# A change to a kernel

A Trainium2 kernel in raw Bass. Each change is traced through the code before it is run; then its result is given, and at the end why.

## The inputs

From the reference program:

~~~python
D_MODEL = 1024
BATCH = 1
SEQ = 256
DEPTH = 1
MEM_LEN = 256
EPS = 1e-6
M_HEADS = 4
M_DV = D_MODEL // 8
M_DQK = M_DV // 2
M_CONV = 4
M_CHUNK = 64
A_HEADS = 8
A_KV_HEADS = 2
A_DH = 64
WINDOW = 128
A_BLOCK = 128
X_HEADS = 4
X_DH = D_MODEL // X_HEADS
P_HEADS = 8
P_NKEYS = 128
P_EXPERTS = P_NKEYS * P_NKEYS
P_KEY_DIM = 128
P_TOPK = 16
P_TOKEN_BLOCK = 128
IN_SIZES = (M_HEADS * M_DQK, M_HEADS * M_DQK, M_HEADS * M_DV, M_HEADS * M_DV, M_HEADS, M_HEADS,
            A_HEADS * A_DH, A_KV_HEADS * A_DH, A_KV_HEADS * A_DH)
P_IN = sum(IN_SIZES)
MIX_WIDTH = M_HEADS * M_DV + A_HEADS * A_DH
DEPTH_2 = 2
SB_HEADS = 8
SB_HEAD_DIM = 64
SB_WIDTH = SB_HEADS * SB_HEAD_DIM
RET_HEADS = 4
RET_HEAD_DIM = 128
RET_WIDTH = RET_HEADS * RET_HEAD_DIM
EVEN_IN = 3 * SB_WIDTH + 4 * RET_WIDTH
GLA_HEADS = 4
GLA_DK = 128
GLA_DV = 256
GLA_K_WIDTH = GLA_HEADS * GLA_DK
GLA_V_WIDTH = GLA_HEADS * GLA_DV
GLA_GATE_RANK = 16
GLA_GATE_TAU = 16.0
D_FF = 2816
CONV_WIDTH = 3
def setup_inputs(seed=0):
    out = dict(first_inputs(seed))
    for name, value in second_inputs(seed + 1).items():
        if name != "x":
            out[name + "_2"] = value
    return out
def setup_inputs(seed=0):
    import zlib
    import numpy as np
    out = dict(_drawn_inputs(seed))
    spreads = {}
    factors = {'conv_b': 3.36,
     'b_igate': 64.0,
     'g_mhead': 4.32,
     'sinks': 2.995,
     'g_cross': 8.0,
     'g_mem': 8.0,
     'g_ffn': 31.894,
     'sb_q_gain_2': 8.0,
     'sb_k_gain_2': 8.0,
     'ret_out_gain_2': 4.913,
     'gla_b_alpha_2': 3.21,
     'gla_out_gain_2': 20.23,
     'ffn_conv_b_2': 8.0,
     'ffn_norm_g_2': 3.973}
    for name, (base, spread) in spreads.items():
        noise = np.random.default_rng([zlib.crc32(name.encode()), seed]).standard_normal(out[name].shape)
        drawn = base * np.exp(spread * noise) if base else spread * noise
        out[name] = __import__('jax').numpy.asarray(drawn.astype(out[name].dtype))
    for name, factor in factors.items():
        out[name] = (out[name] * factor).astype(out[name].dtype)
    return out
~~~

## The kernel

This version passes the check below. Parts that the changes do not touch are left out, as marked.

~~~python
from contextlib import ExitStack
import numpy as np
import concourse.bass as bass
from concourse import mybir
F32 = mybir.dt.float32
F32R = mybir.dt.float32r
U32 = mybir.dt.uint32
I32 = mybir.dt.int32
ALU = mybir.AluOpType
ACT = mybir.ActivationFunctionType
AX = mybir.AxisListType.X
P = 128
D = 1024
T = 256
TB = T // P
KD = D // P
EPS = 1e-6
RAW = 3
HIGH = 3
LOW = 2
SLOT = KD * 256
# ... lines 22 to 26 left out
UNIT = KD * P
# ... lines 28 to 36 left out
SLOT_OF = {}
# ... lines 38 to 40 left out
BEFORE = SLOT_OF["even"]
# ... lines 42 to 48 left out
N_COLS = _c
# ... lines 50 to 80 left out
for _i, _s in enumerate(_steps):
    ROUTE[_i // 2 if _i < 36 else 18 + (_i - 36) * 3 // 5].append(_s)
GATE_AT = [next(q for q in range(PAIRS) if (k, STEPS - 2) in ROUTE[q]) for k in range(4)]
def peer_turns():
    out = []
    for q in range(PAIRS):
# ... lines 87 to 93 stand in the diff
         + [("xq", 3), ("xscore", 4), ("xv", 2), ("xT", 4), ("xout", 4)] + residual_turns("res1", 3, "pq")
         + [("pq", 1), ("spread3", 1), ("pq", 2), ("keys", 4), ("pq", 4)] + peer_turns()
         + [("norm4", 4), ("even", 6), ("sbT", 4), ("even", 1), ("sbz0", 4), ("even", 3), ("sbR0", 4), ("retT", 4), ("sbz1", 4),
            ("even", 2), ("rscore", 4), ("sbR1", 4), ("rout", 4), ("even", 2), ("sbout", 1), ("rT", 2), ("sbout", 1)]
# ... lines 98 to 107 left out
TURN_OF = {}
_seen = {}
for _name, _n in TURNS:
    for _i in range(_n):
# ... lines 112 to 117 stand in the diff
    def __call__(self, ins, sem=None):
        sem = sem or self.own
        self.n[sem.name] = self.n.get(sem.name, 0) + 1
        ins.then_inc(sem, 1)
        self.eng.wait_ge(sem, self.n[sem.name])
def program(nc, t):
    with ExitStack() as ctx:
# ... lines 125 to 144 left out
        h = keep("h", TB, D)
        XH = keep.at
        xh = keep("xh", KD, T, dt=F32R)
        xl = keep("xl", KD, T, dt=F32R)
        cols = keep("cols", N_COLS)
# ... lines 150 to 152 left out
        raw = keep("raw", RAW, SLOT)
        HIGH_AT = keep.at
        whi = keep("whi", HIGH, SLOT, dt=F32R)
        wlo = keep("wlo", LOW, SLOT, dt=F32R)
        xs = keep("xs", D)
# ... lines 158 to 167 left out
        def col(name, i=0, n=1):
            return cols[:, COLS[name][0] + i:COLS[name][0] + i + n]
# ... lines 170 to 178 left out
        kxT = crossed("kxT", KD, T)
        vx = crossed("vx", TB, D)
        m1 = Area(crossed.at)
        memx = m1("memx", TB, D)
        qkpad = m1("qkpad", 4, T + 3)
        wT = Area(crossed.at)("wT", 8, 384)
        memh = m1("memh", KD, T, dt=F32R)
        meml = m1("meml", KD, T, dt=F32R)
# ... lines 187 to 191 left out
        aqT = m1("aqT", 4, T)
        akT = m1("akT", T)
        av = m1("av", TB, P)
# ... lines 195 to 202 left out
        xqT = Area(crossed.at)("xqT", KD, T)
# ... lines 204 to 223 left out
        nh1 = p3("nh1", KD, T, dt=F32R)
        nl1 = p3("nl1", KD, T, dt=F32R)
# ... lines 226 to 250 left out
        g_final = crossing("g_final", D)
# ... lines 252 to 259 left out
        nh2 = block2("nh2", KD, T, dt=F32R)
        nl2 = block2("nl2", KD, T, dt=F32R)
# ... lines 262 to 267 left out
        sq4 = e4("sq4", TB, D)
# ... lines 269 to 277 left out
        rs = sq4[:, :, :].rearrange("p b d -> p (b d)")[:, D:2 * D].rearrange("p (h b d) -> p h b d", h=4, b=2)
# ... lines 279 to 305 left out
        og = Area(ARENA2)("og", TB, D)
        normed = {0: (xh, xl), 1: (memh, meml), 2: (nh1, nl1), 3: (nh1, nl1), 4: (nh2, nl2), 5: (nh2, nl2), 6: (nh2, nl2), 7: (nh2, nl2)}
        gains = {0: "g_mix", 1: "g_mem", 2: "g_cross", 3: "g_ffn", 4: None, 5: "ffn0", 6: "mix1", 7: "ffn1"}
        def gain(n, k):
            return small[:, 312 + k:313 + k] if n == 4 else col(gains[n], k)
        block = ctx.enter_context(nc.Block())
        loaded = [sem(f"raw_loaded{s}") for s in range(RAW)]
        weights_used = sem("weights_used")
        params = sem("params_loaded")
        mem_loaded = sem("mem_loaded")
        S = sem
        def turn(stage, i):
            b, u = TURN_OF[stage, i]
            return ps[b], b, u
        @block.sync
        def _(sp):
            def weights(n):
# ... lines 323 to 338 stand in the diff
                    for i in range(2):
                        sp.wait_ge(S(f"aside{i}"), 16 * (PAIRS // 2))
                    sp.wait_ge(S("unit_used"), P + 2)
                    weights(BEFORE)
                if u < RAW_U:
                    sp.wait_ge(S("weights_split"), BEFORE - 2 + u // 2 + 1)
                else:
                    sp.wait_ge(S("unit_split"), u - RAW_U + 1)
                sp.dma_start(raw_u[:, u % RAW_U, :], t["experts"][u]).then_inc(S(f"unit_loaded{u % RAW_U}"), 16)
            for n in range(BEFORE + 1, N_SLOTS):
                if n < BEFORE + RAW:
                    sp.wait_ge(S("unit_split"), UNITS - RAW_U + 2 * (n - BEFORE))
                weights(n)
            for half in range(2):
                for tb in range(TB):
                    b, u = TURN_OF["res5", 2 * half + tb]
                    sp.wait_ge(bank_drained[b], u + 1)
                    cols_ = slice(half * 512, (half + 1) * 512)
                    sp.dma_start(t["out"][tb * P:(tb + 1) * P, cols_], h[:, tb, cols_]).then_inc(S("stored"), 16)
            sp.wait_ge(S("stored"), 2 * 16 * TB)
# ... lines 359 to 412 left out
        def _(pe):
            cur = {}
            def open_(stage, i):
                bank, b, u = turn(stage, i)
                if u:
                    pe.wait_ge(bank_drained[b], u)
                cur["b"] = b
                return bank
            def close(ins):
                ins.then_inc(bank_full[cur["b"]], 1)
# ... lines 423 to 426 left out
            def slot(name, i, width=256, k=KD):
                n = SLOT_OF[name] + i
                pe.wait_ge(S("weights_split"), n + 1)
                return [w.rearrange("p (k n) -> p k n", k=k) for w in (whi[:, n % HIGH, :], wlo[:, n % LOW, :])]
            def freeing(ins):
                if cur.pop("free", False):
                    ins.then_inc(weights_used, 1)
                return ins
# ... lines 435 to 447 left out
            def three(out, lhs, rhs, first, last, skip=False):
                freeing(pe.matmul(out, lhs[0], rhs[0], start=first, stop=False, skip_group_check=skip))
                pe.matmul(out, lhs[0], rhs[1], start=False, stop=False, skip_group_check=skip)
                return pe.matmul(out, lhs[1], rhs[0], start=False, stop=last, skip_group_check=skip)
            def rows_of(n, i, bank, outs, w, src):
                drained(f"norm{n}", i)
                for out, lhs, rhs in outs:
                    for k in (2 * i, 2 * i + 1):
                        mm = three(out, lhs(w, src, k), rhs(w, src, k), k == 0 and out is outs[0][0], k == KD - 1, True)
# ... lines 457 to 463 left out
            def product_T(out, w, c0, src):
                for k in range(KD):
                    mm = three(out, [p[:, k, c0:c0 + P] for p in w], [x[:, k, :] for x in src], k == 0, k == KD - 1)
                return mm
            def product(out, w, src, tb, ready={}):
                n = out.shape[-1]
                for k in range(KD):
                    for part in ready.get(k, ()):
                        drained(*part)
                    mm = three(out, [x[:, k, tb * P:(tb + 1) * P] for x in src], [p[:, k, 0:n] for p in w],
                               k == 0, k == KD - 1)
                return mm
            def free_slot():
                cur["free"] = True
            def chunk_T(stage, i, name, j, src):
                w = slot(name, j)
                bank = open_(stage, i)
                for c in range(2):
                    mm = product_T(bank[:, c * T:(c + 1) * T], w, c * P, src)
                close(mm)
                free_slot()
            def chunk(stage, i, name, j, src, ready={}):
                w = slot(name, j)
                bank = open_(stage, i)
                for tb in range(TB):
                    mm = product(bank[:, tb * T:(tb + 1) * T], w, src, tb, ready if tb == 0 else {})
                close(mm)
# ... lines 491 to 498 stand in the diff
                if i < 3:
                    pe.wait_ge(S("first_low"), i + 1)
                    w = [x.rearrange("p (k n) -> p k n", k=KD) for x in (whi[:, 0, :], wlo[:, 0, :])]
                else:
                    w = slot("in", 0)
# ... lines 504 to 512 stand in the diff
            bank = open_("w_av", 0)
            for tb in range(TB):
                mm = product(bank[:, tb * P:(tb + 1) * P], w, xn, tb)
            close(mm)
            free_slot()
            drained("w_aq", 0, 1)
            drained("w_gk", 0)
            def head_q(hd, tb):
                o = HALF * (hd // 4)
                return aqT[o:o + HALF, hd % 4, tb * P:(tb + 1) * P], akT[o:o + HALF, :]
            def window_scores(g):
                bank = open_("wscore", g)
# ... lines 525 to 535 left out
            chunk("w_v", 0, "in", 6, xn)
            pe.wait_ge(S("gates_ready"), 2)
            bank = open_("mcols", 0)
# ... lines 539 to 554 left out
            chunk("w_v", 1, "in", 7, xn)
            chunk("w_o", 0, "in", 8, xn)
# ... lines 557 to 563 left out
            chunk("w_o", 1, "in", 9, xn)
# ... lines 565 to 567 left out
            chunk_T("xk", 0, "xk", 0, mem)
            pe.wait_ge(S("mlstm_weights"), 1)
            pe.wait_ge(S("mlstm_ones"), 1)
            drained("w_v", 0, 1)
# ... lines 572 to 579 left out
            chunk_T("xk", 1, "xk", 1, mem)
# ... lines 581 to 588 left out
            chunk_T("xk", 2, "xk", 2, mem)
            drained("w_av", 0)
            drained("wT", *range(8))
            for g in range(2):
                bank = open_("wout", g)
                for c in range(2):
                    for kv in range(2):
# ... lines 596 to 598 left out
                        pe.matmul(out, av[:, 0, o:o + HALF], wT[:, hd, 0:T], start=True, stop=False)
                        mm = pe.matmul(out[:, P:T], av[:, 1, o:o + HALF], wT[:, hd, T:T + P], start=False, stop=True)
                close(mm)
            chunk_T("xk", 3, "xk", 3, mem)
# ... lines 603 to 611 left out
            def residual(stage, name, n, first, slot_of, outs, ready={}, between=None, opening=None):
                for i in range(4):
                    if i == 0 and opening:
                        opening()
                    else:
                        chunk(stage, i, name, i, xn, ready if i == 0 else {})
# ... lines 618 to 624 left out
                w = slot(*slot_of)
                bank = open_(first, 0)
                of = cur["b"]
# ... lines 628 to 633 left out
                cur["b"] = of
                close(mm)
                free_slot()
            residual("res0", "out", 2, "xq", ("xq", 0), outs_T, between=lambda: chunk("xv", 1, "xv_b", 0, mem))
            for i in range(1, 4):
                chunk_T("xq", i, "xq", i, normed[2])
# ... lines 640 to 681 left out
            for part in range(2):
                for i in range(max(1, 4 * part), 4 * part + 4):
                    chunk_T("pq", i, "pq", i, normed[3])
# ... lines 685 to 692 left out
            def unit_done(ins, u):
                if 0 < u < UNITS - 1:
                    ins.then_inc(S("unit_used"), 1)
# ... lines 696 to 716 left out
            for q in range(PAIRS):
# ... lines 718 to 726 left out
                of = cur["b"]
# ... lines 728 to 738 left out
            banks, of = [], []
# ... lines 740 to 874 left out
            def ffn(layer, res):
# ... lines 876 to 879 left out
                banks, of = [], []
# ... lines 881 to 883 left out
                for i in range(11):
                    w = slot(f"down{layer}", i, D, 2)
                    pe.wait_ge(S("ffn_gated"), 22 * layer + 2 * i + 2)
                    for half in range(2):
                        for tb in range(TB):
# ... lines 889 to 892 left out
                            for k in range(2):
                                kk = 2 * i + k
                                mm = three(banks[2 * half + tb][:, :], [x[:, kk, tb * P:(tb + 1) * P] for x in (gh, gl)],
                                           [p[:, k, half * 512:(half + 1) * 512] for p in w], kk == 0, kk == 21)
                            if i == 10:
                                cur["b"] = of[2 * half + tb]
                                close(mm)
                    free_slot()
            ffn(0, "res3")
            w_ga = slot("odd", 0)
            ga = open_("ga", 0)
            of_ga = cur["b"]
# ... lines 905 to 908 left out
            w = slot("odd", 1)
            bank = open_("odd", 0)
            of = cur["b"]
# ... lines 912 to 916 left out
            cur["b"] = of_ga
            close(mm)
            free_slot()
            for i in range(2, 4):
                mm = rows_of(6, i, bank, outs_N(bank), w, normed[6])
            cur["b"] = of
            close(mm)
            free_slot()
            def odd(i, between=None):
                w = slot("odd", 1 + i)
                bank = open_("odd", i)
                of = cur["b"]
# ... lines 929 to 932 left out
                cur["b"] = of
                close(mm)
                free_slot()
            def scaled_heads():
                for tb in range(TB):
                    for q, src in enumerate((qg, kg)):
# ... lines 939 to 952 left out
            for tb in range(TB):
                for q, m in enumerate(("tri64", "blk64")):
# ... lines 955 to 1001 left out
            def first_of_res4():
                w = slot("odd_out", 0)
                bank = open_("res4", 0)
                of = cur["b"]
                def part(half, tb):
                    for k in range(4 * half, 4 * half + 4):
                        mm = three(bank[:, tb * T:(tb + 1) * T], [x[:, k, tb * P:(tb + 1) * P] for x in xn], [p[:, k, :] for p in w],
                                   k == 0 and tb == 0, k == KD - 1, True)
# ... lines 1010 to 1018 left out
                cur["b"] = of
                close(mm)
                free_slot()
# ... lines 1022 to 1026 left out
        def _(act):
            a = Steps(act, S("scalar_done"))
            A = nc.scalar.activation
            def full(stage, i):
                bank, b, u = turn(stage, i)
                act.wait_ge(bank_full[b], u + 1)
                return bank
            def drain(ins, stage, i):
                _, b, u = turn(stage, i)
                ins.then_inc(bank_drained[b], 1)
                act.wait_ge(bank_drained[b], u + 1)
# ... lines 1038 to 1041 left out
            def squares(x, tb, piece, pieces):
                w = D // pieces
                place = slice(piece * w, (piece + 1) * w)
                a(A(xs[:, place], x[:, tb, place], ACT.Square, accum_out=small[:, 4 * tb + piece:4 * tb + piece + 1]),
                  S("squares"))
# ... lines 1047 to 1049 left out
            def split_hi(n):
                act.wait_ge(loaded[n % RAW], 16 * (n // RAW + 1))
                if n >= HIGH:
                    act.wait_ge(weights_used, n - HIGH + 1)
                a(A(whi[:, n % HIGH, :], raw[:, n % RAW, :], ACT.Copy), S("weights_hi"))
            def point(m):
                if m + 2 < N_SLOTS and not BEFORE <= m + 2 < BEFORE + 2:
                    split_hi(m + 2)
            def norm_hi(n, i):
                bank = full(f"norm{n}", i)
                for c in range(2):
                    k = 2 * i + c
                    a(A(normed[n][0][:, k, :], bank[:, c * T:(c + 1) * T], ACT.Copy, scale=gain(n, k)),
                      S("norm_high") if c else None)
            def rooted(n):
                act.wait_ge(S("rooted"), BEHIND.index(n) + 1)
            def by_token(dst, bank, func, stage, i, n=T, r=root):
                for tb in range(TB):
                    ins = A(dst(tb), bank[:, tb * n:(tb + 1) * n], func, scale=r[:, tb:tb + 1])
                    if tb == 0:
                        a(ins)
                drain(ins, stage, i)
            def mix_hi(stage, i, c, tok):
# ... lines 1073 to 1091 stand in the diff
            for tb in range(TB):
                squares(memx, tb, 0, 1)
# ... lines 1094 to 1116 stand in the diff
                    j = 8 * tb + hd
                    at, n = (hd * P, P) if tb == 0 else (1024 + hd * T, T)
                    a(A(wS[:, at:at + n], wS[:, at:at + n], ACT.Exp, scale=HALF ** -0.5, bias=small[:, 128 + j:129 + j],
                        accum_out=small[:, 144 + j:145 + j]))
# ... lines 1121 to 1125 left out
            a(A(mE[:, :, :], mE[:, :, :], ACT.Exp, scale=-1.0), S("mlstm_exp"))
            a(A(small[:, 80:88], mcol[:, 8:16], ACT.Exp, scale=-1.0), S("mlstm_exp"))
            values(1)
            split_hi(10)
            window_exps(1, range(3))
            def output_gates(i):
                bank = full("w_o", i)
                by_token(lambda tb: mo[:, tb, i * T:(i + 1) * T], bank, ACT.Copy, "w_o", i)
            output_gates(0)
            split_hi(11)
# ... lines 1136 to 1138 left out
            split_hi(12)
            a(A(mo[:, :, :], mo[:, :, :], ACT.Sigmoid), S("output_gated"))
            for hd in range(4):
                bank = full("mout", hd)
                drain(A(mnum[:, hd, :, :], bank[:, 0:2 * (P + 1)].rearrange("p (b d) -> p b d", b=2), ACT.Copy), "mout", hd)
            split_hi(13)
            for hd in range(8):
                bank = full("wT", hd)
                drain(A(wT[:, hd, :], bank[:, 0:384], ACT.Copy), "wT", hd)
            split_hi(14)
# ... lines 1149 to 1152 left out
            split_hi(15)
            for tb in range(TB):
                mix_hi("hmT", tb, 0, tb)
            split_hi(16)
            def memory_values(i):
                bank = full("xv", i)
                by_token(lambda tb: vx[:, tb, i * T:(i + 1) * T], bank, ACT.Copy, "xv", i, r=mem_root)
# ... lines 1160 to 1164 left out
            def residual(stage, name, n, between=None):
                def squares_of(i):
                    drained(stage, i)
                    for tb in range(TB):
                        squares(h, tb, i, 4)
                for i in range(4):
                    point(SLOT_OF[name] + i)
                    if i:
                        squares_of(i - 1)
                        norm_hi(n, i - 1)
# ... lines 1175 to 1178 left out
                norm_hi(n, 3)
# ... lines 1180 to 1184 left out
            for i in range(4):
                point(SLOT_OF["xq"] + i)
                bank = full("xq", i)
                drain(A(xqT[:, 2 * i:2 * i + 2, :], bank[:, :].rearrange("p (c t) -> p c t", c=2), ACT.Copy), "xq", i)
            for tb in range(TB):
                act.wait_ge(S("cross_max"), tb + 1)
                for g in range(2):
                    bank = full("xscore", 2 * g + tb)
                    for c in range(2):
                        j = 4 * tb + 2 * g + c
                        ins = A(xP[:, tb, 2 * g + c, :], bank[:, c * T:(c + 1) * T], ACT.Exp, scale=cross_root[:, tb:tb + 1],
                                bias=small[:, 208 + j:209 + j], accum_out=small[:, 216 + j:217 + j])
                        if c == 0:
                            a(ins)
                    drain(ins, "xscore", 2 * g + tb)
# ... lines 1200 to 1202 left out
            for hd in range(4):
                bank = full("xT", hd)
                drain(A(xT[:, hd, :, :], bank[:, :].rearrange("p (k t) -> p k t", k=2), ACT.Copy), "xT", hd)
# ... lines 1206 to 1209 left out
            def keys_out(k):
                part, tb, g = k // 4, k // 2 % 2, 2 * (k // 4) + k % 2
                bank = full("keys", k)
                drain(A((ks0, ks1)[tb][:, 4 * g:4 * g + 4, :], bank[:, :].rearrange("p (c t) -> p c t", c=4), ACT.Copy, scale=root[:, tb:tb + 1]),
                      "keys", k)
            for i in range(8):
                point(SLOT_OF["pq"] + i)
                bank = full("pq", i)
                drain(A(pqT[:, 2 * i:2 * i + 2, :], bank[:, :].rearrange("p (c t) -> p c t", c=2), ACT.Copy), "pq", i)
                if i in (3, 4, 5):
                    for j in {3: (0, 1), 4: (2,), 5: (3,)}[i]:
                        act.wait_ge(S("xn_made"), j + 1)
                        a(A(xh[:, 2 * j:2 * j + 2, :], tmp[:, j % 2, :].rearrange("p (c t) -> p c t", c=2), ACT.Copy), S("xn_high"))
                if i == 3:
                    rooted(3)
                    for k in range(4):
                        keys_out(k)
            def unit_hi(u):
# ... lines 1228 to 1230 left out
                a(A(hi_u[:, u % HIGH_U, :], raw_u[:, u % RAW_U, :], ACT.Copy), S("unit_high"))
            def spread_out(g):
                bank = full("G", g)
                tb, at = GROUP * g // P, GROUP * g % P
                drain(A(spread_g[:, tb, :, at:at + GROUP], bank[:, :].rearrange("p (t i) -> p i t", t=GROUP), ACT.Copy),
# ... lines 1236 to 1240 left out
            def coef_high(q):
# ... lines 1242 to 1244 left out
                a(A(by_block(pair_halves(q)[0]), spread_g[:, :, 2 * q:2 * q + 2, :], ACT.Copy), S("coef_high"))
            for q in range(PAIRS):
# ... lines 1247 to 1256 left out
                if q in SPREAD_AT:
                    tb = SPREAD_AT.index(q)
                    bank = full("sel", tb)
                    drain(A(sel_T[:, :, tb * P:(tb + 1) * P], bank[:, 0:3 * P].rearrange("p (c t) -> p c t", c=3), ACT.Copy),
# ... lines 1261 to 1270 left out
            for q in range(PAIRS):
                for k in range(2):
# ... lines 1273 to 1276 left out
                    if k == 0 and q + 2 == PAIRS:
                        split_hi(BEFORE)
            def even(n):
                split_hi(BEFORE + n)
            def even_out(i):
                bank = full("even", i)
                dst = ev[EVEN[i // 2]]
                by_token(lambda tb: dst[:, tb, (i % 2) * T:(i % 2 + 1) * T], bank, ACT.Silu if i in (10, 11) else ACT.Copy, "even", i)
            for i in range(4):
                norm_hi(4, i)
# ... lines 1287 to 1294 left out
            for tb in range(TB):
                act.wait_ge(S("block1_done"), tb + 1)
                squares(h, tb, 0, 1)
            roots(4)
            even(4)
            rooted(4)
# ... lines 1301 to 1311 left out
            for k in range(4):
                bank = full("sbT", k)
                dst = (sbqT, sbkT)[k % 2][:, :, (k // 2) * P:(k // 2 + 1) * P]
                drain(A(dst, bank[:, :].rearrange("p (c t) -> p c t", c=4), ACT.Copy, scale=small[:, 240 + k % 2:241 + k % 2]),
# ... lines 1316 to 1318 left out
            def softplus(grp, n):
# ... lines 1320 to 1322 left out
                a(A(sbA[:, :, :], sbA[:, :, :], ACT.Exp, scale=-1.0))
# ... lines 1324 to 1335 left out
            for k in range(4):
                bank = full("retT", k)
                dst = (rqT, rkT)[k % 2][:, :, (k // 2) * P:(k // 2 + 1) * P]
                drain(A(dst, bank[:, :].rearrange("p (c t) -> p c t", c=4), ACT.Copy), "retT", k)
# ... lines 1340 to 1357 left out
            def ffn(layer):
                up = f"up{layer}"
                point(SLOT_OF[up])
                for m in range(22):
# ... lines 1362 to 1365 left out
                    a(A(u_raw[:, s, :], bank[:, 0:T], ACT.Copy), S("u_copied"))
# ... lines 1367 to 1371 left out
                    if m:
                        drained(up, m - 1)
                        a(A(gh[:, m - 1, :], gated[:, (m - 1) % 2, :], ACT.Copy), S("gated_high"))
                drained(up, 21)
                a(A(gh[:, 21, :], gated[:, 1, :], ACT.Copy), S("gated_high"))
# ... lines 1377 to 1380 left out
            for tb in range(TB):
                drained("res3", tb)
                squares(h, tb, 0, 2)
            for i in range(4):
                norm_hi(6, i)
            point(SLOT_OF["odd"])
            for tb in range(TB):
                drained("res3", 2 + tb)
                squares(h, tb, 1, 2)
            roots(6)
            def odd_hi(i):
                split_hi(SLOT_OF["odd"] + 1 + i)
            def odd_drain(i):
                bank = full("odd", i)
                by_token(lambda tb: ov[i // 2][:, tb, (i % 2) * T:(i % 2 + 1) * T], bank, ACT.Silu if i >= 8 else ACT.Copy, "odd", i)
            odd_hi(2)
            rooted(6)
# ... lines 1398 to 1401 left out
            a(A(la[:, :, :], la[:, :, :], ACT.Exp, scale=-1.0))
# ... lines 1403 to 1407 left out
            for tb in range(TB):
                bank = full("cum", 2 * tb)
                a(A(lb[:, tb, :], bank[:, :], ACT.Copy))
                a(A(eA[:, tb, :], bank[:, :], ACT.Exp))
                drain(A(eB[:, tb, :], bank[:, :], ACT.Exp, scale=-1.0), "cum", 2 * tb)
# ... lines 1413 to 1421 left out
            for tb in range(TB):
                for q in range(2):
                    bank = full("glaT", 2 * tb + q)
                    dst = (qgT, kgT)[q][:, :, tb * P:(tb + 1) * P]
                    drain(A(dst, bank[:, :].rearrange("p (c t) -> p c t", c=4), ACT.Copy), "glaT", 2 * tb + q)
            odd_hi(7)
            for hd in range(4):
                odd_drain(5 + hd)
                odd_hi(8 + hd)
                for tb in range(TB):
                    bank = full("gout", 2 * hd + tb)
                    drain(A(og[:, tb, hd * T:(hd + 1) * T], bank[:, 0:T], ACT.Copy), "gout", 2 * hd + tb)
# ... lines 1434 to 1447 left out
        def _(dve):
            v = Steps(dve, S("vector_done"))
            V = nc.vector
            def full(stage, i):
                bank, b, u = turn(stage, i)
                dve.wait_ge(bank_full[b], u + 1)
                return bank
            def drain(ins, stage, i):
                _, b, u = turn(stage, i)
                ins.then_inc(bank_drained[b], 1)
                dve.wait_ge(bank_drained[b], u + 1)
            def drained(stage, *which):
                for i in which:
                    _, b, u = turn(stage, i)
# ... lines 1462 to 1472 stand in the diff
                if n == 4:
                    v(V.tensor_tensor(root, root, small[:, 20:22], ALU.mult))
                if n == 2:
                    v(V.tensor_scalar(cross_root, root, T ** -0.5, None, ALU.mult))
                signal("rooted" if n in BEHIND else "mem_rooted")
                if n in SPREADS:
                    for tb in range(TB):
                        v(V.tensor_scalar(diag[:, tb, :], ident, r[:, tb:tb + 1], None, ALU.mult), S("diag_made"))
            def take_spread(n, dst):
                drain(V.tensor_copy(dst[:, :], full(f"spread{n}", 0)[:, 0:T]), f"spread{n}", 0)
            def norm_lo(n, i):
                dve.wait_ge(S("norm_high"), 4 * n + i + 1)
                bank = full(f"norm{n}", i)
                for c in range(2):
                    k = 2 * i + c
                    ins = V.scalar_tensor_tensor(out=normed[n][1][:, k, :], in0=bank[:, c * T:(c + 1) * T], scalar=gain(n, k),
                                                 in1=normed[n][0][:, k, :].bitcast(F32), op0=ALU.mult, op1=ALU.subtract)
                    if c == 0:
                        v(ins)
                drain(ins, f"norm{n}", i)
            def by_spread(dst, bank, stage, i, r=spread):
                drain(V.tensor_tensor(dst, bank[:, :].rearrange("p (c t) -> p c t", c=2),
                                      r[:, :].unsqueeze(1).to_broadcast([P, 2, T]), ALU.mult), stage, i)
            def split_lo(n):
                dve.wait_ge(S("weights_hi"), n + 1)
                if n >= LOW:
                    dve.wait_ge(weights_used, n - LOW + 1)
                v(V.tensor_tensor(wlo[:, n % LOW, :], raw[:, n % RAW, :], whi[:, n % HIGH, :].bitcast(F32), ALU.subtract),
                  S("weights_split"))
            def point(m):
                if m + 1 < N_SLOTS and m + 1 != BEFORE:
                    split_lo(m + 1)
# ... lines 1505 to 1509 left out
            def mix_lo(stage, i, c, tok):
                dve.wait_ge(S("high_made"), order.index((stage, i)) + 1)
                at = (slice(c, c + (2 if tok is None else 4)), slice(0, T) if tok is None else slice(tok * P, (tok + 1) * P))
                drain(V.tensor_tensor(xl[:, at[0], at[1]], turn(stage, i)[0][:, :].rearrange("p (c t) -> p c t", c=2 if tok is None else 4),
                                      xh[:, at[0], at[1]].bitcast(F32), ALU.subtract), stage, i)
            def add_residual(stage, name, n, between=None):
                for i in range(4):
# ... lines 1517 to 1520 left out
                    if i:
                        norm_lo(n, i - 1)
                if between:
                    between()
                norm_lo(n, 3)
# ... lines 1526 to 1529 left out
                        piece = h[:, tb, half * 512:(half + 1) * 512]
                        drain(V.tensor_tensor(piece, bank[:, :], piece, ALU.add), stage, 2 * half + tb)
            v(V.memset(qkpad[:, :, 0:3], 0.0), S("conv_pad"))
            v(V.memset(mv[:, :, :, P:P + 1], 1.0), S("mlstm_ones"))
# ... lines 1534 to 1551 stand in the diff
                by_spread(qkpad[:, 2 * b:2 * b + 2, 3:T + 3], full("w_qk", b), "w_qk", b)
            inv_root(1)
            def conv(c):
                for j in range(4):
                    src, w = qkpad[:, c, j:j + T], col("conv_w", 4 * c + j)
                    if j == 0:
                        v(V.tensor_scalar(qkT[:, c, :], src, w, col("conv_b", c), ALU.mult, ALU.add))
                    else:
                        v(V.scalar_tensor_tensor(out=qkT[:, c, :], in0=src, scalar=w, in1=qkT[:, c, :],
                                                 op0=ALU.mult, op1=ALU.add), S("conv_sum") if j == 3 else None)
            conv(0)
            split_lo(4)
            v(V.memset(gates[0:4, 0, :], 1.0))
            bank = full("w_gk", 0)
            v(V.tensor_tensor(gates[0:4, 3, :], bank[32:36, 0:T], spread[32:36, :], ALU.mult))
            v(V.tensor_scalar(gates[0:4, 3, :], gates[0:4, 3, :], col("b_f")[0:4, :], None, ALU.add))
            v(V.scalar_tensor_tensor(out=gates[0:4, 2, :], in0=gates[0:4, 3, :], scalar=-1.0, in1=gates[0:4, 3, :],
                                     op0=ALU.mult, op1=ALU.max), S("forget_abs"))
            v(V.tensor_tensor(gates[0:4, 1, :], bank[0:4, 0:T], spread[0:4, :], ALU.mult))
# ... lines 1571 to 1579 stand in the diff
            v(V.tensor_tensor(gates[0:4, 5, :], gates[0:4, 1, :], gates[0:4, 4, :], ALU.subtract))
# ... lines 1581 to 1590 stand in the diff
                nh, w = (4, P) if g < 2 else (2, T)
                mask = (cst("band")[:, P:T] if g < 2 else cst("band")).unsqueeze(1).to_broadcast([P, nh, w])
                drain(V.tensor_tensor(wS[:, g * 512:(g + 1) * 512].rearrange("p (h k) -> p h k", h=nh),
# ... lines 1594 to 1602 stand in the diff
            sink = row("sinks").unsqueeze(1).to_broadcast([P, 2, 8])
            m = small[:, 128:144].rearrange("p (b h) -> p b h", b=2)
            s = small[:, 160:176].rearrange("p (b h) -> p b h", b=2)
            v(V.scalar_tensor_tensor(out=m, in0=m, scalar=HALF ** -0.5, in1=sink, op0=ALU.mult, op1=ALU.max))
            v(V.tensor_tensor(s, sink, m, ALU.subtract))
            v(V.tensor_scalar(m, m, -1.0, None, ALU.mult), S("window_max"))
            bank = full("mcols", 0)
            drain(V.tensor_copy(mcol, bank[:, 0:16]), "mcols", 0)
            def key_maxima(g):
                bank = full("mrow", g)
                for c in range(2):
                    hd = 2 * g + c
                    v(V.tensor_scalar(mE[:, hd, 0:T], bank[:, c * T:(c + 1) * T], mcol[:, hd:hd + 1], 0.0,
                                      ALU.subtract, ALU.max))
                    last = V.tensor_scalar(mE[:, hd, T:T + P], bank[:, c * T + P:(c + 1) * T], mcol[:, 4 + hd:5 + hd], 0.0,
                                           ALU.subtract, ALU.max)
                    if c == 0:
# ... lines 1620 to 1626 stand in the diff
            split_lo(9)
            norm_lo(1, 2)
            norm_lo(1, 3)
            split_lo(10)
# ... lines 1631 to 1643 left out
            split_lo(11)
# ... lines 1645 to 1651 left out
            def memory_keys(i):
                by_spread(kxT[:, 2 * i:2 * i + 2, :], full("xk", i), "xk", i, mem_spread)
            window_normalized(0)
            split_lo(12)
# ... lines 1656 to 1672 left out
            split_lo(13)
# ... lines 1674 to 1678 left out
            split_lo(14)
# ... lines 1680 to 1687 left out
            split_lo(15)
# ... lines 1689 to 1691 left out
            def between():
                point(SLOT_OF["xv_b"])
                inv_root(2)
# ... lines 1695 to 1719 left out
            def normed_x_low(j):
                dve.wait_ge(S("xn_high"), j + 1)
                v(V.tensor_tensor(xl[:, 2 * j:2 * j + 2, :], tmp[:, j % 2, :].rearrange("p (c t) -> p c t", c=2),
                                  xh[:, 2 * j:2 * j + 2, :].bitcast(F32), ALU.subtract), S("xn_split"))
# ... lines 1724 to 1742 left out
            def pick(tb, part, s_, which):
                hs = slice(4 * part, 4 * part + 4)
# ... lines 1745 to 1747 left out
                for hd in range(4 * part, 4 * part + 4):
                    if which == 0:
                        last = V.tensor_tensor(onehot[:, hd, :, :], posf[:, s_, hd, :].unsqueeze(2).to_broadcast([P, 16, 16]),
                                               io.unsqueeze(1).to_broadcast([P, 16, 16]), ALU.is_equal)
                    else:
                        last = V.tensor_tensor(onehot[:, hd, :, :], onehot[:, hd, :, :],
                                               i16f[:, 2 * hd + s_, :].unsqueeze(1).to_broadcast([P, 16, 16]), ALU.mult)
                v(last)
            def route(k, step):
                tb, part = k // 2, k % 2
                hs = slice(4 * part, 4 * part + 4)
# ... lines 1759 to 1762 left out
                elif step == 1:
                    places(0, tb, part, 0)
                elif step == 2:
                    strike(0, tb, part)
                elif step == 3:
                    best8(0, tb, part, 1)
                elif step == 4:
                    places(0, tb, part, 1)
                elif step == 5:
                    for hd in range(4 * part, 4 * part + 4):
                        last = V.tensor_tensor(cand[:, hd, :].rearrange("p (a b) -> p a b", a=16),
# ... lines 1774 to 1776 left out
                elif step == 6:
                    best8(1, tb, part, 0)
                elif step == 7:
                    places(1, tb, part, 0)
                elif step == 8:
                    strike(1, tb, part)
                    best8(1, tb, part, 1)
                elif step == 9:
                    places(1, tb, part, 1)
                elif step == 10:
                    lists_ = slice(8 * part, 8 * part + 8)
# ... lines 1788 to 1791 left out
                elif step < 17:
                    pick(tb, part, (step - 11) // 3, (step - 11) % 3)
                elif step == 17:
                    v(V.tensor_tensor(gt, top[:, hs, :], top[:, hs, 0:1].to_broadcast([P, 4, 16]), ALU.subtract), S("gate_diff"))
                elif step == 18:
# ... lines 1797 to 1875 left out
            for half in range(2):
                for tb in range(TB):
                    bank = full("peer", 2 * half + tb)
                    piece = h[:, tb, half * 512:(half + 1) * 512]
                    ins = V.tensor_tensor(piece, bank[:, :], piece, ALU.add)
                    drain(ins, "peer", 2 * half + tb)
# ... lines 1882 to 1982 left out
            for hd in range(4):
                for tb in range(TB):
                    at = 288 + 2 * hd + tb
                    ins = V.scalar_tensor_tensor(out=sq4[:, tb, hd * P:(hd + 1) * P], in0=turn("rout", hd)[0][:, tb * P:(tb + 1) * P],
# ... lines 1987 to 1990 left out
                drain(ins, "rout", hd)
# ... lines 1992 to 2067 left out
            for tb in range(TB):
                drained("cum", 2 * tb)
                bank = full("cum", 2 * tb + 1)
                drain(V.tensor_tensor(cumt[:, tb, :], bank[:, :], lb[:, tb, :], ALU.subtract), "cum", 2 * tb + 1)
# ... lines 2072 to 2166 left out
def pack(inp):
# ... lines 2168 to 2198 left out
    cols = np.zeros((P, N_COLS), np.float32)
# ... lines 2200 to 2238 left out
~~~

## The check

Each version is built for the chip and then run in the instruction-level simulator with its race detector on. The run must end, and the outputs must be finite and agree with the reference within bounds. A version can fail by a data race, a semaphore race, a deadlock, NaN or inf, wrong values, a read of memory that it has not written, or a refusal by the build. The simulator fills memory that was never written with NaN and refuses most reads of bytes that still belong to an earlier tile. The race detector takes semaphore waits and drains, with what follows from them, as order. Queue order serves between TensorE's matmuls and transposes, except in the row-tile case below; on another engine it does not order a compute instruction's write after an earlier compute instruction's read, whatever the distance. It also counts as data races, when nothing orders them, two engines on one PSUM bank and 32-partition quadrant, reads included; two matmuls from different row tiles of one tiling mode into one bank and quadrant; and two Pool instructions in which different Q7 cores both read or both write the same 16 partitions, the cores being counted from each operand's start partition. A wait on an engine's compute instruction covers its earlier compute instructions. Most reads of SBUF or PSUM bytes last written under another tensor's name are refused, padding included.

## Change 1, to the kernel above

~~~diff
--- before.py
+++ after.py
@@ -87,7 +87,7 @@
         out += [("sel", 1)] * (q in SPREAD_AT) + [("A", 1)] + [("keys", 4)] * (q == 0)
         out += [("G", len(groups_of(q)))] if groups_of(q) else []
     return out + [("peer", 4)]
-TURNS = ([("norm0", 4), ("w_qk", 2), ("spread0", 1), ("w_gk", 1), ("w_aq", 2), ("w_av", 1), ("wscore", 6), ("w_v", 1), ("mcols", 1),
+TURNS = ([("norm0", 4), ("w_qk", 2), ("w_gk", 1), ("spread0", 1), ("w_aq", 2), ("w_av", 1), ("wscore", 6), ("w_v", 1), ("mcols", 1),
           ("mrow", 2), ("norm1", 4), ("w_v", 1), ("w_o", 1), ("mscore", 4), ("w_o", 1), ("spread1", 1), ("xk", 1), ("mout", 4),
           ("xk", 1), ("wT", 8), ("xk", 1), ("wout", 2), ("xk", 1), ("hmT", 2), ("xv", 1)]
          + [("res0", 2), ("norm2", 1), ("res0", 1), ("norm2", 1), ("res0", 1), ("norm2", 1), ("xv", 1), ("norm2", 1), ("xq", 1)]
@@ -112,6 +112,8 @@
         _c = len(TURN_OF)
         TURN_OF[_name, _seen.get(_name, 0)] = (_c % 8, _c // 8)
         _seen[_name] = _seen.get(_name, 0) + 1
+X_PARTS = [slice(0, T), slice(T, 2 * T), slice(2 * T, D)]
+QUARTERS = [slice(i * SLOT // 4, (i + 1) * SLOT // 4) for i in range(4)]
 class Steps:
     def __init__(self, eng, own):
         self.eng, self.own, self.n = eng, own, {}
@@ -323,16 +325,17 @@
                 if RAW <= n < BEFORE or n >= BEFORE + RAW:
                     sp.wait_ge(S("weights_split"), n - RAW + 1)
                 sp.dma_start(raw[:, n % RAW, :], t["weights"][n]).then_inc(loaded[n % RAW], 16)
-            sp.dma_start(h[:, :, :], t["x"].rearrange("(b p) d -> p b d", p=P)).then_inc(S("x_loaded"), 16)
             sp.dma_start(kept[:, :], t["const"][:, 0:N_KEPT]).then_inc(S("ident_loaded"), 16)
-            sp.dma_start(cols[:, :], t["cols"]).then_inc(params, 16)
-            weights(0)
+            for i, place in enumerate(X_PARTS):
+                sp.dma_start(h[:, :, place], t["x"][:, place].rearrange("(b p) d -> p b d", p=P)).then_inc(S(f"x_loaded{i}"), 16)
+            sp.dma_start(raw[:, 0, SLOT // 2:], t["weights"][0][:, SLOT // 2:]).then_inc(loaded[0], 16)
             weights(1)
             weights(2)
+            weights(3)
             sp.dma_start(memx[:, :, :], t["mem"].rearrange("(b p) d -> p b d", p=P)).then_inc(mem_loaded, 16)
             sp.dma_start(const[:, :], t["const"][:, N_KEPT:]).then_inc(S("const_loaded"), 16)
             sp.dma_start(rows[:, :], t["rows"][0:N_ROWS].partition_broadcast(P)).then_inc(S("rows_loaded"), 16)
-            for n in range(3, BEFORE):
+            for n in range(4, BEFORE):
                 weights(n)
             for u in range(UNITS):
                 if u == UNITS - 4:
@@ -491,8 +494,9 @@
                 free_slot()
             xn = (xh, xl)
             pe.wait_ge(S("ident_loaded"), 16)
-            pe.wait_ge(S("x_loaded"), 16)
             for i in range(4):
+                if i < 3:
+                    pe.wait_ge(S(f"x_loaded{i}"), 16)
                 norm_T(0, h, i)
             bank = open_("w_qk", 0)
             for i in range(4):
@@ -504,9 +508,28 @@
                 mm = rows_of(0, i, bank, outs_T(bank), w, xn)
             close(mm)
             free_slot()
-            chunk_T("w_qk", 1, "in", 1, xn)
+            bank = open_("w_qk", 1)
+            for half in range(2):
+                if half == 0:
+                    pe.wait_ge(S("second_low"), 1)
+                    w = [x.rearrange("p (k n) -> p k n", k=KD) for x in (whi[:, 1, :], wlo[:, 1, :])]
+                else:
+                    w = slot("in", 1)
+                for c in range(2):
+                    for k in range(4 * half, 4 * half + 4):
+                        mm = three(bank[:, c * T:(c + 1) * T], [p[:, k, c * P:(c + 1) * P] for p in w], [x[:, k, :] for x in xn],
+                                   k == 0 and c == 0, k == KD - 1, True)
+            close(mm)
+            free_slot()
+            w = slot("in", 2)
+            bank = open_("w_gk", 0)
+            of = cur["b"]
+            product_T(bank[:, 0:T], w, 0, xn)
             spread_roots(0)
-            chunk_T("w_gk", 0, "in", 2, xn)
+            mm = product_T(bank[:, T:2 * T], w, P, xn)
+            cur["b"] = of
+            close(mm)
+            free_slot()
             for i in range(2):
                 chunk_T("w_aq", i, "in", 3 + i, xn)
             w = slot("in", 5)
@@ -1073,19 +1096,30 @@
                 bank = full(stage, i)
                 a(A(xh[:, c:c + (2 if tok is None else 4), slice(0, T) if tok is None else slice(tok * P, (tok + 1) * P)],
                     bank[:, :].rearrange("p (c t) -> p c t", c=2 if tok is None else 4), ACT.Copy), S("high_made"))
+            act.dma_start(cols[:, :], t["cols"]).then_inc(params, 16)
+            for i in range(2):
+                act.dma_start(raw[:, 0, QUARTERS[i]], t["weights"][0][:, QUARTERS[i]]).then_inc(S(f"first_loaded{i}"), 16)
             act.wait_ge(S("mlstm_ones"), 1)
             a(A(xs[:, 0:1], mv[:, 0, 0, P:P + 1], ACT.Copy))
-            act.wait_ge(params, 16)
-            for i in range(4):
-                norm_hi(0, i)
+            for i, place in enumerate(QUARTERS):
+                if i < 2:
+                    act.wait_ge(S(f"first_loaded{i}"), 16)
+                elif i == 2:
+                    act.wait_ge(loaded[0], 16)
+                a(A(whi[:, 0, place], raw[:, 0, place], ACT.Copy), S("weights_hi") if i == 3 else S("first_high"))
                 if i == 0:
-                    act.wait_ge(loaded[0], 16)
-                place = slice(i * SLOT // 4, (i + 1) * SLOT // 4)
-                a(A(whi[:, 0, place], raw[:, 0, place], ACT.Copy), S("weights_hi") if i == 3 else S("first_high"))
-            split_hi(1)
+                    act.wait_ge(params, 16)
+                bank = full("norm0", i)
+                for c in range(2):
+                    k = 2 * i + c
+                    a(A(xh[:, k, :], bank[:, c * T:(c + 1) * T], ACT.Copy, scale=gain(0, k)), S("norm_high") if c else S("first_norm"))
+            act.wait_ge(loaded[1], 16)
+            for half in range(2):
+                place = slice(half * SLOT // 2, (half + 1) * SLOT // 2)
+                a(A(whi[:, 1, place], raw[:, 1, place], ACT.Copy), S("weights_hi") if half else S("second_high"))
+            for tb in range(TB):
+                squares(h, tb, 0, 1)
             split_hi(2)
-            for tb in range(TB):
-                squares(h, tb, 0, 1)
             roots(0)
             split_hi(3)
             act.wait_ge(mem_loaded, 16)
@@ -1094,23 +1128,27 @@
             split_hi(4)
             roots(1)
             split_hi(5)
+            split_hi(6)
             act.wait_ge(S("forget_abs"), 1)
             a(A(gates[0:4, 2, :], gates[0:4, 2, :], ACT.Exp, scale=-1.0))
             a(A(gates[0:4, 2, :], gates[0:4, 2, :], ACT.Ln, bias=1.0), S("forget_log"))
-            split_hi(6)
             split_hi(7)
-            for i in range(4):
+            rooted(0)
+            by_token(lambda tb: av[:, tb, :], full("w_av", 0), ACT.Copy, "w_av", 0, P)
+            def conv_silu(i):
                 act.wait_ge(S("conv_sum"), i + 1)
                 a(A(qkT[:, i, :], qkT[:, i, :], ACT.Silu), S("conv_ready"))
-            rooted(0)
-            by_token(lambda tb: av[:, tb, :], full("w_av", 0), ACT.Copy, "w_av", 0, P)
+            conv_silu(0)
             split_hi(8)
+            conv_silu(1)
             def values(i):
                 bank = full("w_v", i)
                 by_token(lambda tb: mv[:, tb, 2 * i:2 * i + 2, 0:P], bank, ACT.Copy, "w_v", i)
             values(0)
             for i in range(4):
                 norm_hi(1, i)
+            conv_silu(2)
+            conv_silu(3)
             split_hi(9)
             def window_exps(tb, hds):
                 for hd in hds:
@@ -1462,11 +1500,14 @@
                     dve.wait_ge(bank_drained[b], u + 1)
             def signal(name):
                 dve.nop().then_inc(S(name), 1)
-            def inv_root(n):
+            def mean_squares(n):
                 dve.wait_ge(S("squares"), TB * sum(PIECES[:n + 1]))
                 ss = small[:, 0:8].rearrange("p (b i) -> p b i", b=TB)[:, :, 0:PIECES[n]]
                 v(V.tensor_reduce(small[:, 8:10], ss, AX, ALU.add))
                 v(V.tensor_scalar(small[:, 8:10], small[:, 8:10], 1.0 / D, EPS, ALU.mult, ALU.add), S("means"))
+            def inv_root(n):
+                if n:
+                    mean_squares(n)
                 dve.wait_ge(S("roots"), n + 1)
                 r = root if n in BEHIND else mem_root
                 v(V.reciprocal(r, small[:, 10:12]))
@@ -1534,18 +1575,33 @@
             dve.wait_ge(params, 16)
             dve.wait_ge(S("ident_loaded"), 16)
             v(V.tensor_tensor(small[:, 312:320], col("g_final", 0, 8), col("mix0", 0, 8), ALU.mult), S("gains_mixed"))
-            for i in range(4):
-                norm_lo(0, i)
-                place = slice(i * SLOT // 4, (i + 1) * SLOT // 4)
+            for i, place in enumerate(QUARTERS):
                 if i < 3:
                     dve.wait_ge(S("first_high"), i + 1)
                 else:
                     dve.wait_ge(S("weights_hi"), 1)
                 v(V.tensor_tensor(wlo[:, 0, place], raw[:, 0, place], whi[:, 0, place].bitcast(F32), ALU.subtract),
                   S("weights_split") if i == 3 else S("first_low"))
-            split_lo(1)
+                bank = full("norm0", i)
+                for c in range(2):
+                    k = 2 * i + c
+                    dve.wait_ge(S("norm_high") if c else S("first_norm"), i + 1)
+                    ins = V.scalar_tensor_tensor(out=xl[:, k, :], in0=bank[:, c * T:(c + 1) * T], scalar=gain(0, k),
+                                                 in1=xh[:, k, :].bitcast(F32), op0=ALU.mult, op1=ALU.subtract)
+                    if c == 0:
+                        v(ins)
+                drain(ins, "norm0", i)
+            for half in range(2):
+                place = slice(half * SLOT // 2, (half + 1) * SLOT // 2)
+                if half == 0:
+                    dve.wait_ge(S("second_high"), 1)
+                else:
+                    dve.wait_ge(S("weights_hi"), 2)
+                v(V.tensor_tensor(wlo[:, 1, place], raw[:, 1, place], whi[:, 1, place].bitcast(F32), ALU.subtract),
+                  S("weights_split") if half else S("second_low"))
+            mean_squares(0)
+            split_lo(2)
             inv_root(0)
-            split_lo(2)
             split_lo(3)
             take_spread(0, spread)
             for b in range(2):
@@ -1571,9 +1627,10 @@
             v(V.tensor_scalar(gates[0:4, 1, :], gates[0:4, 1, :], col("b_i")[0:4, :], None, ALU.add))
             v(V.tensor_scalar(gates[0:4, 3, :], gates[0:4, 3, :], 0.0, None, ALU.min))
             drain(V.tensor_tensor(akT[:, :], bank[:, T:2 * T], spread[:, :], ALU.mult), "w_gk", 0)
-            conv(1)
             split_lo(5)
-            by_spread(aqT[:, 0:2, :], full("w_aq", 0), "w_aq", 0)
+            for i in range(2):
+                by_spread(aqT[:, 2 * i:2 * i + 2, :], full("w_aq", i), "w_aq", i)
+            split_lo(6)
             dve.wait_ge(S("forget_log"), 1)
             v(V.tensor_tensor(gates[0:4, 3, :], gates[0:4, 3, :], gates[0:4, 2, :], ALU.subtract))
             v(V.tensor_tensor_scan(gates[0:4, 4, :], gates[0:4, 0, :], gates[0:4, 3, :], 0.0, ALU.mult, ALU.add))
@@ -1581,10 +1638,6 @@
             v(V.tensor_tensor_scan(gates[0:4, 7, :], gates[0:4, 5, :], gates[0:4, 5, :], 0.0, ALU.max, ALU.max),
               S("gates_ready"))
             v(V.tensor_tensor(gates[0:4, 6, :], gates[0:4, 7, :], gates[0:4, 4, :], ALU.add), S("gates_ready"))
-            by_spread(aqT[:, 2:4, :], full("w_aq", 1), "w_aq", 1)
-            split_lo(6)
-            conv(2)
-            conv(3)
             dve.wait_ge(S("const_loaded"), 16)
             def window_masked(g):
                 bank = full("wscore", g)
@@ -1594,9 +1647,13 @@
                                       bank[:, :].rearrange("p (h k) -> p h k", h=nh), mask, ALU.add), "wscore", g)
             for g in range(4):
                 window_masked(g)
+            conv(1)
             split_lo(7)
             for g in range(4, 6):
                 window_masked(g)
+            conv(2)
+            conv(3)
+            split_lo(8)
             dve.wait_ge(S("rows_loaded"), 16)
             v(V.tensor_reduce(small[:, 128:136], wS[:, 0:1024].rearrange("p (h k) -> p h k", h=8), AX, ALU.max))
             v(V.tensor_reduce(small[:, 136:144], wS[:, 1024:3072].rearrange("p (h k) -> p h k", h=8), AX, ALU.max))
@@ -1620,7 +1677,6 @@
                         v(last)
                 drain(last, "mrow", g)
             key_maxima(0)
-            split_lo(8)
             key_maxima(1)
             norm_lo(1, 0)
             norm_lo(1, 1)
~~~

### Trace

**Step 1. The hunks in order.**
- TURNS: `w_gk` moves before `spread0`. Turn indices become w_gk 6 and spread0 7.
- New constants `X_PARTS` (0:256, 256:512, 512:1024) and `QUARTERS` (four pieces of 512 columns, SLOT = 2048).
- SP: x arrives in three DMAs on `x_loaded0..2`. Only the second half of raw slot 0 goes on `loaded[0]`. `weights(3)` moves ahead of mem, const and rows.
- PE: per-part x waits; `w_qk` 1 is done in two k halves behind `second_low`; `spread_roots(0)` moves inside the `w_gk` group.
- ACT: issues cols and two raw quarters on its own queue. Quarter splits alternate with norm0 copies, using `first_norm` and `norm_high`. Slot 1 splits in halves. `split_hi(6)` and the conv Silu steps move.
- DVE: `mean_squares` is split out; quarter `wlo` alternates with norm0 low parts; slot 1 goes in halves; conv, `aqT`, `split_lo(6)` and `split_lo(8)` move.

**Step 2. Turn order.** Do PE's opens follow TURNS? `open_("w_gk", 0)` takes bank 6, then `spread_roots(0)` takes spread0 at bank 7. `cur["b"] = of` is restored before `close(mm)`, so bank 6's full count is raised by w_gk's last matmul. Both turns are first uses (u = 0).

**Step 3. Raw slot 0.** Three DMAs fill it: two quarters on ACT's queue and columns 1024:2048 on SP's. ACT waits `first_loaded0`, then `first_loaded1`, then `loaded[0]` at 16; quarter 3 lies in the same SP DMA as quarter 2. `weights(3)` overwrites slot 0 after `sp.wait_ge(S("weights_split"), 1)`. DVE raises that only after quarter 3's subtract, itself behind `weights_hi` 1. The later wait for n = 3 is 16*(3//3+1) = 32, and its increment is issued only after the wait for 16 was passed. Every quarter has its own completion wait.

**Step 4. x parts.** norm_T 0 needs columns 0:256, norm_T 1 needs 256:512, and norm_T 2 and 3 need 512:1024. The waits for i = 0, 1, 2 cover these. ACT's `squares(h, ...)` follow `full("norm0", 3)`, which follows all three loads.

**Step 5. Params.** ACT waits `params` after whi quarter 0 and before the first `gain(0, k)`. DVE waits `params` before its first gain. The cols DMA precedes both in ACT's program, with nothing ahead of it to block it.

**Step 6. norm0, first trip, i = 0.** Bank 0 is `ps[0]`: 512 fp32, so `bank[:, 0:256]` and `bank[:, 256:512]` are the two halves of one 2 KiB bank on all 128 partitions.

ACT runs, for c = 0, `a(A(xh[:, 0, :], bank[:, 0:T], ...), S("first_norm"))` and waits for its own increment. It then at once runs c = 1, `a(A(xh[:, 1, :], bank[:, T:2T], ...), S("norm_high"))`.

DVE runs `bank = full("norm0", 0)`. For c = 0 it waits `first_norm` ≥ 1 and issues the `scalar_tensor_tensor` with `in0=bank[:, 0:T]`. Only for c = 1 does it wait `norm_high` ≥ 1.

Does anything order DVE's c = 0 read against ACT's c = 1 read? DVE's entry waits are `first_high` 1, `bank_full` and `first_norm` 1, all raised before ACT's c = 1 instruction completes. On ACT's side, between c = 0 and c = 1 there is only its own wait on `first_norm`; no DVE semaphore is awaited. Once `first_norm` rises, both engines may be reading bank 0 together.

The columns differ, but the Trainium skill's PSUM page says collisions go by bank and 32-partition quadrant, reads against reads included, even at disjoint columns. The check counts that as a data race too. In the code before, `norm_lo(0, i)` waited `dve.wait_ge(S("norm_high"), 4 * n + i + 1)` before both reads, so ACT had left the bank.

**Step 7. Other trips.** For i = 1, 2, 3 in banks 1, 2, 3 the same pair recurs: `first_norm` i+1 releases DVE's even-k read while ACT's odd-k read has no DVE wait in front. Could the wlo quarter subtract delay DVE enough to order them? A delay is not an order, and the detector takes only waits and drains. The race holds in all four trips.

**Step 8. Slot 1 halves.** ACT waits `loaded[1]` 16, writes whi half 0 (`second_high`), then half 1 (`weights_hi` 2). DVE follows with `second_low`, then `weights_split` 2. PE's half 0 reads k 0..3, columns 0:1024, which is half 0. Its half 1 goes through `slot("in", 1)`, waiting `weights_split` 2. The start flag is set only at k = 0, c = 0, so one clear serves the bank. c = 1's first matmul finds cleared bits and overwrites.

**Step 9. Slots and deadlock.** `split_lo(2)` needs `weights_used` 1, from w_qk 1's first matmul, which needs only `second_low`. `split_lo(3)` needs 2, from w_gk's first matmul after `weights_split` 3; that matmul stands before `spread_roots(0)`. `split_hi(6)` needs 4, from w_aq 1's first matmul behind `split_lo(4)`, which DVE reaches before waiting on `forget_log`. `split_lo(7)` needs 6, from w_v 0's first matmul behind `split_lo(6)`. No cycle shows here.

`split_lo(8)` needs 7, from w_v 1's first matmul, after mcols, mrow and norm1. The norm1 banks (turns 21 to 24) need wscore 2 to 5 drained, and all are masked before `split_lo(8)`. The PE lines between mcols and w_v 1 are left out, so whether they await mcols being drained is not visible.

**Step 10. Moved reads.** `mean_squares(0)` waits for the squares before `roots(0)` needs `means`. ACT issues the squares before `split_hi(2)`, so `split_lo(2)` after `mean_squares(0)` is satisfiable. Conv and Silu keep matching `conv_sum` counts 1 to 4. The two aqT writes each wait on their own w_aq bank.

**Step 11. Weighing.** The unordered ACT and DVE reads of one norm0 bank exist on every schedule and are met at the start of the kernel. The hidden stretch behind `split_lo(8)` is later and only possible. The forecast is a data race by PSUM bank conflict in bank 0.

Verdict before the run: it fails with a data race (chance of passing: 4 in 100).

### Result

The version failed with a data race.

~~~text
PsumBankConflict: PSUM bank conflict (core 0): DVE READ(bank0) and the earlier Activation READ(bank0) both use PSUM bank 0, partitions 0-31, and nothing orders them: the earlier instruction is Activation instruction #7 and engine DVE is only synchronized with Activation instructions through #6.
Prior Instruction I-14483 : ACT Activation wait:S[first_norm]>=1 out=[dt.float32r@xh_50_set+256:[[2048, 128], [1, 256]]] in=[dt.float32@bank0_set+256:[[512, 128], [1, 256]], 0, dt.float32@cols_52_set+1:[[272, 128], [1, 1]], 0] func=ActivationFunctionType.Copy  update:S[norm_high]++1
Current Instruction I-18223 : DVE TensorScalarPtr wait:S[first_norm]>=1 out=[dt.float32r@xl_51_set:[[2048, 128], [1, 256]]] in=[dt.float32@bank0_set:[[512, 128], [1, 256]], dt.float32@cols_52_set:[[272, 128], [1, 1]], dt.float32@xh_50_set:[[2048, 128], [1, 256]]] op0=AluOpType.mult reverse0=False op1=AluOpType.subtract reverse1=False apply_transpose=False is_tensor_scalar_addr=False is_scalar_tensor_tensor=True is_tensor_tensor_scan=False negate_second_output=False  update:S[vector_done]++1
~~~

## Trying a fix

Steps 6 and 7 found this. ACT #7 is the c = 1 copy, input `bank0_set+256`, raising `norm_high`; the DVE read of `bank0_set` waits only `first_norm` ≥ 1, so it is synchronized through #6. All four trips need `norm_high` i + 1 before DVE's first bank read.

~~~diff
--- before.py
+++ after.py
@@ -1584,7 +1584,7 @@
                   S("weights_split") if i == 3 else S("first_low"))
                 bank = full("norm0", i)
+                dve.wait_ge(S("norm_high"), i + 1)
                 for c in range(2):
                     k = 2 * i + c
-                    dve.wait_ge(S("norm_high") if c else S("first_norm"), i + 1)
                     ins = V.scalar_tensor_tensor(out=xl[:, k, :], in0=bank[:, c * T:(c + 1) * T], scalar=gain(0, k),
                                                  in1=xh[:, k, :].bitcast(F32), op0=ALU.mult, op1=ALU.subtract)
~~~

`norm_high` i + 1 comes from ACT's last read of that bank, so both DVE reads follow it in all four trips. ACT's copies await no result of this DVE step, hence no cycle; `first_norm` remains ACT's own wait. The remaining risk is a fault hidden behind this one, chiefly `split_lo(8)` ahead of the mcols drain: if the left-out lines before w_v 1 await that drain, the run deadlocks. Nothing printed shows such a wait, so a pass is more likely. Chance of passing: 80 in 100.

The patched version passed the check.

The patched version passed, though it was not run on a chip. The patch cures the fault: both DVE reads now follow ACT's second copy. It gives up only the overlap of ACT's odd-k copy with DVE's even-k low part, which one bank does not allow. The deadlock that the forecast feared rested on left-out lines and did not occur. `first_norm` is left with ACT as its only printed waiter.

## Why change 1 failed

The deciding rule is on the Trainium skill's PSUM page: two engines on one bank and 32-partition quadrant collide, reads against reads and disjoint columns included. Before the change, the wait on `norm_high` at the head of `norm_lo(0, i)` protected these lines.

The fault is also one that a chip can meet: that page reports `PSUM_COLLISION`, status 1004, and mostly wrong data for colliding reads. Whether these short reads would meet in time on a chip was not tried.

The trace in hindsight. The forecast was right, and step 6 decided it. The last sentence of step 3 is false as worded: quarters 2 and 3 come in one SP DMA and share the one wait for `loaded[0]` at 16, which covers both. Step 7 extends the fault to banks 1, 2 and 3 from the same lines; the failing run stopped at bank 0, so those three were not reported by a run, and the patch covers them with the same wait. Step 9's doubt about `split_lo(8)` rested on left-out lines between mcols and w_v 1. The patched version keeps that order and passed, so in the simulator it does not deadlock. The same pass agrees with steps 3, 4, 8 and 10 on the split loads, the slot 1 halves and the moved reads.

To carry over. When a hand-off of a PSUM bank between two engines is split into finer signals, check that each access by one engine is ordered, before or after, against each access by the other to that bank and quadrant, reads included, and not only against those to the same columns.
